# A change to a kernel

A Trainium2 kernel in raw Bass. Each change is traced through the code before it is run; then its result is given, and at the end why.

## The inputs

From the reference program:

~~~python
D_MODEL = 1024
BATCH = 1
SEQ = 256
DEPTH = 2
ROPE_THETA = 10000.0
NORM_EPS = 1e-6
Q_BLOCK = 128
MOBA_HEADS = 8
MOBA_HEAD_DIM = 64
MOBA_BLOCK = 256
MOBA_TOPK = 3
MOBA_Q_CHUNK = 32
DIFF_HEADS = 4
DIFF_HEAD_DIM = 64
DIFF_V_DIM = 2 * DIFF_HEAD_DIM
MOBA_W = MOBA_HEADS * MOBA_HEAD_DIM
DIFF_QK_W = DIFF_HEADS * 2 * DIFF_HEAD_DIM
DIFF_V_W = DIFF_HEADS * DIFF_V_DIM
EVEN_IN = 3 * MOBA_W + 2 * DIFF_QK_W + DIFF_V_W
EVEN_MIX = MOBA_W + DIFF_V_W
EVEN_SPLITS = (MOBA_W, 2 * MOBA_W, 3 * MOBA_W, 3 * MOBA_W + DIFF_QK_W, 3 * MOBA_W + 2 * DIFF_QK_W)
MLA_HEADS = 16
MLA_Q_RANK = 256
MLA_KV_RANK = 128
MLA_NOPE = 64
MLA_ROPE = 32
MLA_V = 64
ODD_IN = MLA_Q_RANK + MLA_KV_RANK + MLA_ROPE
ODD_MIX = MLA_HEADS * MLA_V
N_GROUPS = 4
EXPERTS_PER_GROUP = 8
N_EXPERTS = N_GROUPS * EXPERTS_PER_GROUP
EXPERT_TOPK = 2
EXPERT_FF = 256
N_EVEN = (DEPTH + 1) // 2
N_ODD = DEPTH // 2
kernel_name = "hybrid_moba_diffattn_mla_hiermoe"
_drawn_inputs = setup_inputs
def setup_inputs(seed: int = 0) -> dict:
    key = jax.random.key(seed)
    ks = jax.random.split(key, 32)
    D = D_MODEL
    def nrm(k, shape, scale):
        return jax.random.normal(k, shape, jnp.float32) * scale
    return {
        "x": nrm(ks[0], (BATCH, SEQ, D), 1.0),
        "attn_norm": 1.0 + nrm(ks[1], (DEPTH, D), 0.02),
        "ev_w_in": nrm(ks[2], (N_EVEN, D, EVEN_IN), D ** -0.5),
        "ev_lambda_q1": nrm(ks[3], (N_EVEN, DIFF_HEAD_DIM), 0.1),
        "ev_lambda_k1": nrm(ks[4], (N_EVEN, DIFF_HEAD_DIM), 0.1),
        "ev_lambda_q2": nrm(ks[5], (N_EVEN, DIFF_HEAD_DIM), 0.1),
        "ev_lambda_k2": nrm(ks[6], (N_EVEN, DIFF_HEAD_DIM), 0.1),
        "ev_subln": 1.0 + nrm(ks[7], (N_EVEN, DIFF_V_DIM), 0.02),
        "ev_w_out": nrm(ks[8], (N_EVEN, EVEN_MIX, D), EVEN_MIX ** -0.5),
        "od_w_in": nrm(ks[9], (N_ODD, D, ODD_IN), D ** -0.5),
        "od_q_norm": 1.0 + nrm(ks[10], (N_ODD, MLA_Q_RANK), 0.02),
        "od_kv_norm": 1.0 + nrm(ks[11], (N_ODD, MLA_KV_RANK), 0.02),
        "od_w_q_up": nrm(ks[12], (N_ODD, MLA_Q_RANK, MLA_HEADS * (MLA_NOPE + MLA_ROPE)), MLA_Q_RANK ** -0.5),
        "od_w_kv_up": nrm(ks[13], (N_ODD, MLA_KV_RANK, MLA_HEADS * (MLA_NOPE + MLA_V)), MLA_KV_RANK ** -0.5),
        "od_w_out": nrm(ks[14], (N_ODD, ODD_MIX, D), ODD_MIX ** -0.5),
        "ffn_norm": 1.0 + nrm(ks[15], (DEPTH, D), 0.02),
        "moe_w_group": nrm(ks[16], (DEPTH, D, N_GROUPS), D ** -0.5),
        "moe_b_group": nrm(ks[17], (DEPTH, N_GROUPS), 0.01),
        "moe_w_expert": nrm(ks[18], (DEPTH, D, N_EXPERTS), D ** -0.5),
        "moe_b_expert": nrm(ks[19], (DEPTH, N_EXPERTS), 0.01),
        "moe_w_gate": nrm(ks[20], (DEPTH, N_EXPERTS, D, EXPERT_FF), D ** -0.5),
        "moe_w_up": nrm(ks[21], (DEPTH, N_EXPERTS, D, EXPERT_FF), D ** -0.5),
        "moe_w_down": nrm(ks[22], (DEPTH, N_EXPERTS, EXPERT_FF, D), EXPERT_FF ** -0.5),
        "final_norm": 1.0 + nrm(ks[23], (D,), 0.02),
    }
def setup_inputs(seed=0):
    import zlib
    import numpy as np
    out = dict(_drawn_inputs(seed))
    spreads = {}
    factors = {'ev_lambda_q2': 8.0,
     'od_q_norm': 5.362,
     'od_kv_norm': 2.848,
     'moe_b_group': 3.764,
     'moe_b_expert': 3.341,
     'final_norm': 2.904}
    for name, (base, spread) in spreads.items():
        noise = np.random.default_rng([zlib.crc32(name.encode()), seed]).standard_normal(out[name].shape)
        drawn = base * np.exp(spread * noise) if base else spread * noise
        out[name] = __import__('jax').numpy.asarray(drawn.astype(out[name].dtype))
    for name, factor in factors.items():
        out[name] = (out[name] * factor).astype(out[name].dtype)
    return out
~~~

## The kernel

This version passes the check below. Parts that the changes do not touch are left out, as marked.

~~~python
import math
from contextlib import ExitStack
import concourse.bass as bass
from concourse import mybir
F32 = mybir.dt.float32
I32 = mybir.dt.int32
U32 = mybir.dt.uint32
ALU = mybir.AluOpType
ACT = mybir.ActivationFunctionType
AX = mybir.AxisListType
P = 128
EPS = 1e-6
BIG = 1e30
SLOTS = 32
LANES = 4
SLOTS_W = 5
def trunk(nc, x, attn_norm, ev_w_in, ev_lambda_q1, ev_lambda_k1, ev_lambda_q2, ev_lambda_k2, ev_subln, ev_w_out,
          od_w_in, od_q_norm, od_kv_norm, od_w_q_up, od_w_kv_up, od_w_out, ffn_norm, moe_w_group, moe_b_group,
          moe_w_expert, moe_b_expert, moe_w_gate, moe_w_up, moe_w_down, final_norm, rope_tab, out):
    _, S, D = x.shape
    T = S // P
    C = D // P
    LAYERS = attn_norm.shape[0]
    NG = moe_w_group.shape[2]
    NE = moe_w_expert.shape[2]
    EPG = NE // NG
    FF = moe_w_gate.shape[3]
    FC = FF // P
    QUARTS = NE // LANES
    HD = ev_lambda_q1.shape[1]
    HALF = HD // 2
    DV = ev_subln.shape[1]
    DH = ev_w_in.shape[2] // 512
    QR, KR = od_q_norm.shape[1], od_kv_norm.shape[1]
    ODN = od_w_in.shape[2]
    RR = ODN - QR - KR
    NH1 = 16
    QH = od_w_q_up.shape[2] // NH1
    NOPE = QH - RR
    LAM_INIT = 0.8 - 0.6 * math.exp(-0.3 * 0)
    SCALE = [HD ** -0.5, QH ** -0.5]
    assert T == 2 and C == 8 and FC == 2 and DH == 6 and QH == 96 and NE * 8 == S
    ctx = ExitStack()
    with ctx:
        def sb(name, shape, dt=F32):
            return ctx.enter_context(nc.sbuf_tensor(name, shape, dt))
        def sem(name):
            return ctx.enter_context(nc.semaphore(name))
        ps = [ctx.enter_context(nc.psum_tensor(f"ps{i}", [P, 512], F32)) for i in range(8)]
        UNIT = 2 * 2 * C * FF
        assert UNIT == LANES * FC * D
        weights = sb("weights", [P, SLOTS_W, UNIT])
        w_gu = weights[:, :, :].rearrange("p s (e k c f) -> p s e k c f", e=2, k=2, c=C)
        w_dn = weights[:, :, :].rearrange("p s (e c n) -> p s e c n", e=LANES, c=FC)
        GU_AT = [[0, 1], [3, 4]]
        DN_AT = 2
        stream_raw = [weights[:, 3, UNIT // 2 * h:UNIT // 2 * (h + 1)] for h in range(2)]
        qk_raw = weights[:, 4, :]
        kv_up_raw = weights[:, DN_AT, 0:P * NH1]
        qT0 = qk_raw[:, 0:8 * S].rearrange("p (b s) -> p b s", b=8)
# ... lines 61 to 64 left out
        hT = sb("hT", [P, C, S])
# ... lines 66 to 68 left out
        scr = sb("scr", [P, 3072])
        rot = [scr[:, 512 * i:512 * i + 512] for i in range(2)]
        tmp_cos, tmp_sin = scr[:, 1024:1536], scr[:, 1536:2048]
        prob = [scr[:, 384 * i:384 * i + 384] for i in range(4)]
        probT = [scr[:, 2048:2432], scr[:, 2432:2816], scr[:, 1536:1920]]
        junk = [scr[:, D * t:D * t + D] for t in range(T)]
        junk_late = [scr[:, 2 * D:3 * D], junk[1]]
        on = scr[:, 0:D]
        z1 = scr[:, 2048:2048 + T * ODN].rearrange("p (t n) -> p t n", t=T)
        xgT = scr[:, 0:C * P].rearrange("p (c s) -> p c s", c=C)
        ysb = scr[:, 0:D]
        hid = scr[:, 1024:1280].rearrange("p (c f) -> p c f", c=FC)
        hidT = scr[:, 1280:1536].rearrange("p (c s) -> p c s", c=FC)
        comb = scr[:, 1536:1792]
        pick = scr[:, 1792:2048].rearrange("p (t e s) -> p t e s", t=T, e=LANES)
        sil = scr[:, 1792:2048]
        pickg = scr[:, 2048:2304].rearrange("p (t e s) -> p t e s", t=T, e=LANES)
        kr_in = scr[:, 2880:3072].rearrange("p (t n) -> p t n", t=T)
        lamv = scr[:, 2816:3072].rearrange("p (k n) -> p k n", k=4)
        gain = sb("gain", [P, D])
        lat = gain
        cqT = lat[:, 0:2 * S].rearrange("p (c s) -> p c s", c=2)
# ... lines 91 to 93 left out
        ident = sb("ident", [P, P])
# ... lines 95 to 101 left out
        SMALLS = 4 + 3 + 2 * LAYERS
# ... lines 103 to 106 left out
        idx1 = sb("idx1", [P, NE])
        thr = sb("thr", [1, QUARTS, 8])
        before = sb("before", [1, QUARTS + 1, QUARTS])
# ... lines 110 to 126 left out
        ex2, den, w1, w2 = st[:, 126:128], st[:, 128:130], st[:, 130:132], st[:, 132:134]
        rt = scr[:, 1024:1024 + 6 * T * NE]
        lg, lge, routed, second = (rt[:, T * NE * k:T * NE * (k + 1)].rearrange("p (t e) -> p t e", t=T)
                                   for k in range(4))
        best = rt[:, 4 * T * NE:6 * T * NE].rearrange("p (t k e) -> p t k e", t=T, k=2)
        lgp = sb("lgp", [P, T, 8])[:, :, :]
        top = sb("top", [P, 2, T, 8])[:, :, :, :]
        where = sb("where", [P, 2, T, 8], U32)[:, :, :, :]
        lgg = sb("lgg", [P, T, NG])[:, :, :]
        other = sb("other", [P, T, NG])[:, :, :]
        pos = sb("pos", [P, T, NE])[:, :, :]
        gate = sb("gate", [P, T, NE])[:, :, :]
        exceeds = scr[0:1, 1024:1024 + 8 * QUARTS].rearrange("p (q m) -> p q m", m=8)
        cnt_ge = scr[0:1, 1408:1408 + (QUARTS + 1) * QUARTS].rearrange("p (k q) -> p k q", q=QUARTS)
        def bc(ap, shape, axis):
            for a in axis:
                ap = ap.unsqueeze(a)
            return ap.to_broadcast(shape)
        x_loaded = [sem("x0_loaded"), sem("x1_loaded")]
        smalls_loaded, w_in_first = sem("smalls_loaded"), [sem("w_in_first0"), sem("w_in_first1")]
        gcol_loaded = sem("gcol_loaded")
# ... lines 148 to 166 left out
        L2 = range(LAYERS)
# ... lines 168 to 183 left out
        q_roped, kv_evac, qrT_ready, qT_evac = sem("q_roped"), sem("kv_evac"), sem("qrT_ready"), sem("qT_evac")
        lg_ready = [sem(f"logits_ready{i}") for i in L2]
        gexp = [sem(f"group_exp{i}") for i in L2]
        eexp = [sem(f"expert_exp{i}") for i in L2]
        gmax_ready = [sem(f"group_max{i}") for i in L2]
        emax_ready = [sem(f"expert_max{i}") for i in L2]
        routed_ready = [sem(f"routed{i}") for i in L2]
        pos_ready = [sem(f"pos_ready{i}") for i in L2]
        hp_ready = [sem(f"hp_ready{i}") for i in L2]
        bounds_ready = [sem(f"bounds_ready{i}") for i in L2]
        pick_made = [sem(f"pick_made{i}") for i in L2]
        pick_ready = [sem(f"pick_ready{i}") for i in L2]
        xg_ready = [[sem(f"xg_ready{i}_{h}") for h in range(2)] for i in L2]
        xgT_a = [sem(f"xgT_act{i}") for i in L2]
        xgT_d = [sem(f"xgT_dve{i}") for i in L2]
        cT = [sem(f"comb_transposed{i}") for i in L2]
        comb_sb = [sem(f"comb_sb{i}") for i in L2]
        a_done = [sem(f"gate_up_done{i}") for i in L2]
        silu_done = [sem(f"silu_done{i}") for i in L2]
        hid_ready = [sem(f"hid_ready{i}") for i in L2]
        hidT_ready = [sem(f"hidT_ready{i}") for i in L2]
        hidT_sb = [sem(f"hidT_sb{i}") for i in L2]
        b_half = [sem(f"down_half{i}") for i in L2]
        b_done = [sem(f"down_done{i}") for i in L2]
        y_a = [sem(f"y_act{i}") for i in L2]
# ... lines 209 to 220 left out
        def value_products_at(s):
            return range(4 + 2 * s, 6 + 2 * s) if s < 2 else range(6 + s, 7 + s) if s < 10 else range(0)
# ... lines 223 to 240 left out
        NSTEP = 16
        def unit(layer, s):
            if not 0 <= s < NSTEP:
                return None
            if layer == 1 or s < 8:
                return s
            return 8 + (s - 9) // 2 if s % 2 else None
        def diff(layer, s):
            return layer == 0 and s >= 8
        def buffer_of(layer, u):
            return (u % 2, u - 1) if layer == 0 and u >= 8 else (u % 3, u - 2)
        WO_AT, WO_LOADS = [[0, 1], [1, 0]], [[3, 4], [6, 5]]
        FILL_FROM, FILLS = [12, 7], [7, 12]
        WO_BANK = [[0, 1, 6, 7], [2, 3, 6, 7]]
# ... lines 255 to 259 left out
        def jobs_of(eng, l, q):
            _, pair = nc.values_load_multi_w_load_instructions(
                bounds[0:1, l, bass.ds(q, 2)], engines=[eng.engine], min_val=0, max_val=8 * QUARTS)
            return pair
        def load_router(eng, l):
            eng.dma_start(wr[:, :, 0:NG], moe_w_group[l].rearrange("(p c) g -> p c g", c=C)).then_inc(wr_loaded, 16)
            eng.dma_start(wr[:, :, NG:], moe_w_expert[l].rearrange("(p c) g -> p c g", c=C)).then_inc(wr_loaded, 16)
        block = ctx.enter_context(nc.Block())
        @block.sync
        def _(sp):
            def load_stream(slot, dst, src):
                sp.dma_start(dst, src).then_inc(stream_loaded[slot], 16)
            def load_gu(l, q, part, parity, experts=range(2)):
                for e in experts:
                    for k, w in enumerate((gate_dram, up_dram)):
                        sp.dma_start(w_gu[:, GU_AT[parity][part], e, k].rearrange("p c f -> p (c f)"),
                                     w[l, q * LANES + 2 * part + e]).then_inc((gua_loaded, gub_loaded)[part][parity], 16)
            def load_down(l, q, parity):
                for e in range(LANES):
                    sp.dma_start(w_dn[:, DN_AT, e].rearrange("p c n -> p (c n)"), down_dram[l, q * LANES + e]
                                 ).then_inc(dn_loaded[parity], 16)
            w_in = ev_w_in[0].rearrange("(p c) n -> p c n", c=C)
            w_in_sb = [s.rearrange("p (c n) -> p c n", c=C) for s in stream_raw]
            def load_w_out(l, w, half, h):
                v = w[0].rearrange("(c p) n -> p c n", p=P)
                load_stream(h, stream_raw[h].rearrange("p (c n) -> p c n", c=C // 2), v[:, 4 * half:4 * half + 4, :])
# ... lines 286 to 310 left out
            def jobs_before(l, q):
                return sp.value_load(bounds[0:1, l, bass.ds(q, 1)], min_val=1, max_val=8 * QUARTS)
            def experts(l):
                sp.wait_ge(s_ready, NSTEP * l + NSTEP)
                load_gu(l, 1, 1, 1)
                sp.wait_ge(wo_ready, 4 * l + 4)
                load_gu(l, 1, 0, 1)
                sp.wait_ge(bounds_ready[l], 1)
                with sp.Fori(0, QUARTS // 2 - 1) as i:
                    for half in range(2):
                        q = 2 * i + 2 + half
                        before_last = jobs_before(l, q - 1)
                        sp.wait_ge(a_done[l], before_last)
                        load_gu(l, q, 0, half)
                        sp.wait_ge(b_done[l], before_last)
                        load_down(l, q - 1, 1 - half)
                        load_gu(l, q, 1, half)
                sp.wait_ge(b_done[l], jobs_before(l, QUARTS - 1))
                load_down(l, QUARTS - 1, 1)
            experts(0)
# ... lines 331 to 333 left out
            load_stream(1, stream_raw[1][:, 0:2 * QH * NH1].rearrange("p (c n) -> p c n", c=2),
                        od_w_q_up[0].rearrange("(c p) n -> p c n", p=P))
            sp.wait_ge(b_done[0], jobs_before(0, QUARTS))
            sp.dma_start(kv_up_raw, od_w_kv_up[0]).then_inc(kv_up_loaded, 16)
            load_gu(1, 0, 0, 0)
# ... lines 339 to 355 left out
        def _(pool):
            g = nc.gpsimd
            steps = [0]
            def then(ins):
                steps[0] += 1
                ins.then_inc(pool_step, 1)
                pool.wait_ge(pool_step, steps[0])
# ... lines 363 to 387 left out
            def scale_router(l):
                pool.wait_ge(wr_loaded, 32 * (l + 1))
                pool.wait_ge(early_loaded, 16 * 2)
                g.tensor_tensor(wr[:, :, :], wr[:, :, :], bc(gcol[:, 2 * l + 1, :], [P, C, NG + NE], [2]), ALU.mult
                                ).then_inc(wr_ready, 1)
            scale_router(0)
            pool.wait_ge(kr_evac, 2)
            g.tensor_copy(kT1[NOPE:QH, :, :], bc(krT[NOPE:QH, :], [RR, NH1, S], [1])).then_inc(kr_spread, 1)
            pool.wait_ge(kr_spread, 1)
            scale_router(1)
        @block.tensor
        def _(pe):
            mm, tr = nc.tensor.matmul, nc.tensor.transpose
            def keep_clock(products):
                for i in range(products):
                    mm(ps[6][:, :], ident[:, :], xs[:, 0, 0:512], start=True, stop=True)
            def transpose_x(n, t):
                if n == 0:
                    pe.wait_ge(x_loaded[t], 16)
                else:
                    pe.wait_ge(xr[n][t], 2)
                v = xs[:, t, :].rearrange("s (p c) -> s c p", c=C)
                for h in range(2):
                    for j in range(4):
                        i = tr(ps[2 * t + h][:, P * j:P * j + P], v[:, 4 * h + j, :], ident[:, :])
                    i.then_inc(xT_ready, 1)
# ... lines 414 to 445 left out
            def value_products(which):
                w = stream_raw[1].rearrange("p (c n) -> p c n", c=C)
                for k in which:
                    c, t = divmod(k, T)
                    m = mm(ps[2 + t][:, :], hT[:, c, P * t:P * t + P], w[:, c, :], start=(c == 0), stop=(c == C - 1),
                           skip_group_check=True)
                    if c == C - 1:
                        m.then_inc(z_ready, 1)
# ... lines 454 to 522 left out
            def out_product(l, t, n, c):
                w = stream_raw[WO_AT[l][c // 4]].rearrange("p (c n) -> p c n", c=4)
                return mm(ps[WO_BANK[l][2 * t + n]][:, :], oT[:, c, P * t:P * t + P],
                          w[:, c % 4, 512 * n:512 * n + 512], start=(c == 0), stop=(c == C - 1),
                          skip_group_check=True)
            def out_loaded(l, half):
                pe.wait_ge(stream_loaded[WO_AT[l][half]], 16 * WO_LOADS[l][half])
            def out_products_between(l, s):
                if s - FILL_FROM[l] in range(FILLS[l]):
                    c, n = divmod(s - FILL_FROM[l], 2)
                    if n == 0:
                        if c % 4 == 0:
                            out_loaded(l, c // 4)
                        pe.wait_ge(oT_evac, 6 * l + (4 if l == 0 else c + 1))
                    out_product(l, 0, n, c)
            def rest_of_half0(l):
                for i in range(FILLS[l], 8):
                    out_product(l, 0, i % 2, i // 2)
                pe.wait_ge(pT_evac, 12 * l + (12 if l == 0 else 16))
                for n in range(2):
                    for c in range(4):
                        out_product(l, 1, n, c)
# ... lines 545 to 564 left out
            def residual(t, n):
                mm(ps[2 * t + n][:, :], ident[:, :], xs[:, t, 512 * n:512 * n + 512], start=True, stop=False,
                   skip_group_check=True)
            def router_product(l, t):
                if t == 0:
                    pe.wait_ge(wr_ready, l + 1)
                pe.wait_ge(hT_ready, 6 * l + 4 + t + 1)
                pe.wait_ge(xT_act[l], t + 1)
                for c in range(C):
                    m = mm(ps[4 + t][:, 0:NG + NE], hT[:, c, P * t:P * t + P], wr[:, c, :],
                           start=(c == 0), stop=(c == C - 1))
                m.then_inc(lg_ready[l], 1)
            def transpose_latents(t):
                pe.wait_ge(zn_ready, t + 1)
                for c in range(2):
                    tr(ps[6][:, S * c + P * t:S * c + P * t + P], z1[:, t, P * c:P * c + P], ident[:, :])
                tr(ps[7][:, P * t:P * t + P], z1[:, t, QR:QR + KR], ident[:, :])
                tr(ps[7][0:QH, S + P * t:S + P * t + P], kr_in[:, t, :], ident[:, :]).then_inc(cT_ready, 1)
            def project1():
                pe.wait_ge(stream_loaded[0], 16 * 4)
# ... lines 585 to 632 left out
            def key_value_product(what, i, b):
                wkv = kv_up_raw.rearrange("p (h k d) -> p h k d", h=NH1, k=2)
                if what == "v":
                    t, n = divmod(i, 2)
                    m = mm(b[:, :], ckvT[:, P * t:P * t + P], wkv[:, 8 * n:8 * n + 8, 1, :], start=True, stop=True)
                else:
                    for r in range(2):
                        m = mm(b[0:NOPE, S * r:S * r + S], wkv[:, 2 * i + r, 0, :], ckvT, start=True, stop=True)
                m.then_inc(kvmm_ready, 1)
# ... lines 642 to 655 left out
            def experts(l):
                pe.wait_ge(bounds_ready[l], 1)
                pe.wait_ge(hp_ready[l], 2)
                with pe.Fori(0, QUARTS // 2) as i:
                    for half in range(2):
                        q = 2 * i + half
                        first, end = jobs_of(pe, l, q)
                        gen = 16 * LANES * (QUARTS // 2 * l + 1) + i * (16 * LANES)
                        with pe.Fori(first, end) as job:
                            pe.wait_ge(pick_ready[l], job + 1)
                            for c in range(C):
                                for t in range(T):
                                    m = mm(ps[4 + c // 4][:, P * (c % 4):P * (c % 4) + P], hp[:, t, P * c:P * c + P],
                                           pick[:, t].rearrange("p e s -> p (e s)"), start=(t == 0), stop=(t == 1))
                                if c % 4 == 3:
                                    m.then_inc(xg_ready[l][c // 4], 1)
                            for t in range(T):
                                m = tr(ps[7][:, 256 + P * t:256 + P * t + P], pickg[:, t].rearrange("p e s -> p (e s)"),
                                       ident[:, :])
                            m.then_inc(cT[l], 1)
                            pe.wait_ge(gua_loaded[half], gen)
                            pe.wait_ge(gub_loaded[half], gen)
                            pe.wait_ge(xgT_a[l], job + 1)
                            for c in range(C):
                                if c == 4:
                                    pe.wait_ge(xgT_d[l], job + 1)
                                for e in range(LANES):
                                    m = mm(ps[6][SLOTS * e:SLOTS * e + SLOTS, :], xgT[:, c, SLOTS * e:SLOTS * e + SLOTS],
                                           w_gu[:, GU_AT[half][e // 2], e % 2, :, c, :], start=(c == 0),
                                           stop=(c == C - 1))
                            m.then_inc(a_done[l], 1)
                            pe.wait_ge(hid_ready[l], job + 1)
                            for c in range(FC):
                                m = tr(ps[7][:, P * c:P * c + P], hid[:, c, :], ident[:, :])
                            m.then_inc(hidT_ready[l], 1)
                            pe.wait_ge(dn_loaded[half], gen)
                            pe.wait_ge(hidT_sb[l], job + 1)
                            for n in range(2):
                                for c in range(FC):
                                    for e in range(LANES):
                                        m = mm(ps[4 + n][SLOTS * e:SLOTS * e + SLOTS, :],
                                               hidT[:, c, SLOTS * e:SLOTS * e + SLOTS],
                                               w_dn[:, DN_AT, e, c, 512 * n:512 * n + 512], start=(c == 0),
                                               stop=(c == FC - 1))
                                m.then_inc((b_half, b_done)[n][l], 1)
                            pe.wait_ge(comb_sb[l], job + 1)
                            for n in range(2):
                                pe.wait_ge((y_a, y_d)[n][l], job + 1)
                                for t in range(T):
                                    m = mm(ps[2 * t + n][:, :], comb[:, P * t:P * t + P],
                                           ysb[:, 512 * n:512 * n + 512], start=False, stop=False,
                                           skip_group_check=True)
                                    if n == 1:
                                        m.then_inc((comb0_done, comb_done)[t][l], 1)
# ... lines 710 to 731 left out
        def _(act):
            A = nc.scalar.activation
# ... lines 734 to 747 left out
            def project0():
                for what, i in proj0:
# ... lines 750 to 754 left out
                    elif what == "T":
# ... lines 756 to 759 left out
                        if n % 3 == 0:
                            nc.scalar.copy(qT0[:, b0:b0 + 4, P * t:P * t + P], src).then_inc(qk_evac, 1)
                        else:
                            act.wait_ge(kzero, 1)
# ... lines 764 to 766 left out
            def attention(l):
                for s in range(NSTEP + 4):
# ... lines 769 to 776 left out
                    if u is not None:
                        act.wait_ge(pT_ready, 12 * l + u + 1)
                        buf, used = buffer_of(l, u)
                        if used >= 1:
                            act.wait_ge(pv_done, 12 * l + used)
                        nc.scalar.copy(probT[buf], ps[6 + u % 2][:, 0:3 * P]).then_inc(pT_evac, 1)
                    if l == 1 and s < len(late):
                        key_value_out(*late[s], ps[2 + s % 2])
# ... lines 785 to 799 left out
                    elif u is not None and u % 2:
                        act.wait_ge(pv_done, 12 * l + u + 1)
                        nc.scalar.copy(oT[:, u // 2, :], ps[u // 2 % 2][:, 0:S]).then_inc(oT_evac, 1)
            def project1():
                act.wait_ge(rstd_ready, 2 * 2 + T)
                def latents(t):
                    act.wait_ge(z1_ready, t + 1)
                    A(z1[:, t, :], ps[4 + t][:, 0:ODN], ACT.Identity, scale=rstd[:, t:t + 1]).then_inc(z1_sb, 1)
                    act.wait_ge(z1_sb, t + 1)
                    A(rot[t][:, 0:QR], z1[:, t, 0:QR], ACT.Square, accum_out=ss1[:, t, 0:1])
                    A(rot[t][:, QR:QR + KR], z1[:, t, QR:QR + KR], ACT.Square, accum_out=ss1[:, t, 1:2]
                      ).then_inc(ss1_ready, 1)
                def latent_root(t):
                    act.wait_ge(ms1_ready, t + 1)
                    A(rs1[:, t, :], ms1[:, t, :], ACT.Sqrt).then_inc(rs1_ready, 1)
                def latents_out(t):
                    act.wait_ge(cT_ready, t + 1)
                    for c in range(2):
                        A(cqT[:, c, P * t:P * t + P], ps[6][:, S * c + P * t:S * c + P * t + P], ACT.Identity,
                          scale=gq[:, c:c + 1])
                    A(ckvT[:, P * t:P * t + P], ps[7][:, P * t:P * t + P], ACT.Identity, scale=gkv[:, 0:1]
                      ).then_inc(cT_evac, 1)
                    nc.scalar.copy(krT[NOPE:QH, P * t:P * t + P], ps[7][NOPE:QH, S + P * t:S + P * t + P]
                                   ).then_inc(kr_evac, 1)
# ... lines 824 to 839 left out
            def key_value_out(what, i, b):
                act.wait_ge(kvmm_ready, kv_list.index((what, i)) + 1)
                if what == "v":
                    t, n = divmod(i, 2)
                    nc.scalar.copy(vh[:, t, 512 * n:512 * n + 512], b[:, :]).then_inc(kv_evac, 1)
                else:
                    nc.scalar.copy(kT1[0:NOPE, 2 * i:2 * i + 2, :].rearrange("p h s -> p (h s)"), b[0:NOPE, :]
                                   ).then_inc(kv_evac, 1)
            def route(l):
                act.wait_ge(gmax_ready[l], 1)
                A(lgg[:, :], lgg[:, :], ACT.Exp).then_inc(gexp[l], 1)
                act.wait_ge(emax_ready[l], 1)
                A(ex2, ex2, ACT.Exp).then_inc(eexp[l], 1)
            def experts(l):
                act.wait_ge(bounds_ready[l], 1)
                with act.Fori(0, QUARTS // 2) as i:
                    for half in range(2):
                        q = 2 * i + half
                        first, end = jobs_of(act, l, q)
                        with act.Fori(first, end) as job:
                            act.wait_ge(xg_ready[l][0], job + 1)
                            nc.scalar.copy(xgT[:, 0:4, :].rearrange("p c s -> p (c s)"), ps[4][:, :]
                                           ).then_inc(xgT_a[l], 1)
                            act.wait_ge(a_done[l], job + 1)
                            A(sil, ps[6][:, 0:FF], ACT.Silu).then_inc(silu_done[l], 1)
                            act.wait_ge(hidT_ready[l], job + 1)
                            nc.scalar.copy(hidT[:, :, :].rearrange("p c s -> p (c s)"), ps[7][:, 0:256]
                                           ).then_inc(hidT_sb[l], 1)
                            act.wait_ge(b_half[l], job + 1)
                            nc.scalar.copy(ysb[:, 0:512], ps[4][:, :]).then_inc(y_a[l], 1)
                A(spare, ones[:, 0:1], ACT.Sqrt)
                jobs = act.value_load(bounds[0:1, l, QUARTS:QUARTS + 1], min_val=1, max_val=8 * QUARTS)
                act.wait_ge(comb0_done[l], jobs)
                for n in range(2):
                    nc.scalar.copy(xs[:, 0, 512 * n:512 * n + 512], ps[n][:, :]).then_inc(xr[2 * l + 2][0], 1)
            def small(dst, src, **kw):
                act.dma_start(dst, src, **kw).then_inc(smalls_loaded, 16)
            act.dma_start(gcol[:, 0::2, :], attn_norm.rearrange("l (p c) -> p l c", c=C)).then_inc(gcol_loaded, 16)
            for dst, src in ((gcol[:, 1::2, :], ffn_norm.rearrange("l (p c) -> p l c", c=C)),
                             (rope[:, :, :], rope_tab.rearrange("(t p) f -> p t f", p=P))):
# ... lines 880 to 911 left out
        def _(dve):
            V = nc.vector
            links = [0]
            def link(ins):
                links[0] += 1
                ins.then_inc(chain, 1)
                dve.wait_ge(chain, links[0])
            def norm(n):
                if n == 0:
                    dve.wait_ge(gcol_loaded, 16)
                for t in range(T):
                    norm_tile(n, t)
# ... lines 924 to 938 left out
            def for_router(l, t):
                n = 2 * l + 1
                norm_tile(n, t)
                dve.wait_ge(rstd_ready, 2 * n + t + 1)
                if t == 0:
                    dve.wait_ge(gain_loaded, 16 * (l + 1))
                V.scalar_tensor_tensor(hp[:, t, :].rearrange("s (c p) -> s p c", c=C),
                                       xs[:, t, :].rearrange("s (p c) -> s p c", c=C), rstd[:, t:t + 1],
                                       gain[:, :].rearrange("s (p c) -> s p c", c=C), ALU.mult, ALU.mult
                                       ).then_inc(hp_ready[l], 1)
            def rotate(dst, src, cos, sin, width, h):
                a = tmp_cos[:, 0:width].rearrange("p (n k h) -> p n k h", k=2, h=h)
                b = tmp_sin[:, 0:width].rearrange("p (n k h) -> p n k h", k=2, h=h)
                V.tensor_tensor(a, src, cos, ALU.mult)
                link(V.tensor_tensor(b, src, sin, ALU.mult))
                V.tensor_tensor(dst[:, :, 0, :], a[:, :, 0, :], b[:, :, 1, :], ALU.subtract)
                return V.tensor_tensor(dst[:, :, 1, :], a[:, :, 1, :], b[:, :, 0, :], ALU.add)
            def project0():
# ... lines 957 to 962 left out
                for r, i in enumerate(rope_items):
# ... lines 964 to 977 left out
                    V.tensor_tensor(d[:, :, 0, :], a[:, :, 0, :], b[:, :, 1, :], ALU.subtract)
                    V.tensor_tensor(d[:, :, 1, :], a[:, :, 1, :], b[:, :, 0, :], ALU.add).then_inc(z_roped, 1)
            def attention(l):
                for s in range(NSTEP + 1):
                    if s < NSTEP:
# ... lines 983 to 990 left out
                        if s >= 4:
                            u4 = unit(l, s - 4)
                            dve.wait_ge(pT_ready, 12 * l + (u4 if u4 is not None else unit(l, s - 3)) + 1)
                        V.tensor_tensor_reduce(prob[k][:, 0:P], ps[4 + s % 2][:, 0:P], mask[:, P:2 * P], 1.0, -3.0 * BIG,
                                               ALU.add, ALU.max, mx[:, k, 0:1])
                        link(V.tensor_tensor_reduce(prob[k][:, P:3 * P], ps[4 + s % 2][:, P:3 * P], mask[:, 0:2 * P],
                                                    1.0, -3.0 * BIG, ALU.add, ALU.max, mx[:, k, 1:2]))
                        V.tensor_scalar(nm[:, k, :], mx[:, k, :], -SCALE[l], None, ALU.mult).then_inc(m_ready, 1)
                    if s >= 1:
                        j = s - 1
# ... lines 1001 to 1003 left out
                        if diff(l, j) and j % 2:
# ... lines 1005 to 1008 left out
                            V.scalar_tensor_tensor(prob[k0][:, P:3 * P], prob[k][:, P:3 * P], rs[:, k, 1:2],
                                                   prob[k0][:, P:3 * P], ALU.mult, ALU.add).then_inc(p_ready, 1)
                        else:
                            V.tensor_scalar(prob[k][:, 0:P], prob[k][:, 0:P], rs[:, k, 0:1], None, ALU.mult)
# ... lines 1013 to 1018 left out
            def add_residual(l):
                for t in range(T):
                    for n in range(2):
                        dve.wait_ge(wo_ready, 4 * l + 2 * t + n + 1)
                        v = xs[:, t, 512 * n:512 * n + 512]
                        V.tensor_tensor(v, v, ps[WO_BANK[l][2 * t + n]][:, :], ALU.add).then_inc(xr[2 * l + 1][t], 1)
                        if (t, n) == (1, 0):
                            for_router(l, 0)
                for_router(l, 1)
# ... lines 1028 to 1060 left out
            def route(l):
# ... lines 1062 to 1089 left out
                link(V.tensor_tensor(best, bc(idx[:, :], [P, T, 2, NE], [1, 1]), bc(where[:, 1, :, 0:2], [P, T, 2, NE], [3]),
                                     ALU.is_equal))
                V.tensor_tensor(routed, best[:, :, 0, :], best[:, :, 1, :], ALU.add).then_inc(routed_ready[l], 1)
                E3 = [P, T, NE]
                dve.wait_ge(gexp[l], 1)
# ... lines 1095 to 1104 left out
                link(V.tensor_reduce(cmax, ps[5][0:1, 2 * NE:3 * NE].rearrange("p (q e) -> p q e", e=LANES), AX.X,
                                     ALU.max))
                link(V.tensor_tensor(exceeds, bc(cmax, [1, QUARTS, 8], [2]), thr[:, :, :], ALU.is_gt))
                link(V.tensor_reduce(rnd, exceeds, AX.X, ALU.add))
                link(V.tensor_tensor(cnt_ge[:, :, :], before[:, :, :], bc(rnd, [1, QUARTS + 1, QUARTS], [1]), ALU.mult))
                with nc.allow_low_precision(reason="sums of small whole numbers"):
                    V.tensor_reduce(bounds[:, l, 0:QUARTS + 1], cnt_ge[:, :, :], AX.X, ALU.add
                                    ).then_inc(bounds_ready[l], 1)
                link(V.scalar_tensor_tensor(pos, ps[5][:, 0:2 * NE].rearrange("p (t e) -> p t e", t=T), 1.0, routed,
                                            ALU.add, ALU.mult))
            def experts(l):
                dve.wait_ge(bounds_ready[l], 1)
                with dve.Fori(0, QUARTS // 2) as i:
                    for half in range(2):
                        q = 2 * i + half
                        first, end = jobs_of(dve, l, q)
                        lanes = bass.ds(q * LANES, LANES)
                        with dve.Fori(first, end) as job:
                            for t in range(T):
                                m = V.tensor_tensor(pick[:, t], bc(idx1[:, 0:SLOTS], [P, LANES, SLOTS], [1]),
                                                    bc(pos[:, t, lanes], [P, LANES, SLOTS], [2]), ALU.is_equal)
                            m.then_inc(pick_made[l], 1)
                            dve.wait_ge(pick_made[l], job + 1)
                            for t in range(T):
                                m = V.tensor_tensor(pickg[:, t], pick[:, t], bc(gate[:, t, lanes], [P, LANES, SLOTS], [2]),
                                                    ALU.mult)
                            m.then_inc(pick_ready[l], 1)
                            V.tensor_scalar(pos[:, :, lanes], pos[:, :, lanes], -float(SLOTS), None, ALU.add)
                            dve.wait_ge(xg_ready[l][1], job + 1)
                            V.tensor_copy(xgT[:, 4:8, :].rearrange("p c s -> p (c s)"), ps[5][:, :]).then_inc(xgT_d[l], 1)
                            dve.wait_ge(cT[l], job + 1)
                            V.tensor_copy(comb, ps[7][:, 256:512]).then_inc(comb_sb[l], 1)
                            dve.wait_ge(silu_done[l], job + 1)
                            V.tensor_tensor(hid[:, :, :].rearrange("s c f -> s f c"),
                                            sil.rearrange("s (f c) -> s f c", c=FC),
                                            ps[6][:, FF:2 * FF].rearrange("s (f c) -> s f c", c=FC), ALU.mult
                                            ).then_inc(hid_ready[l], 1)
                            dve.wait_ge(b_done[l], job + 1)
                            V.tensor_copy(ysb[:, 512:1024], ps[5][:, :]).then_inc(y_d[l], 1)
                            dve.wait_ge(y_d[l], job + 1)
                jobs = dve.value_load(bounds[0:1, l, QUARTS:QUARTS + 1], min_val=1, max_val=8 * QUARTS)
                dve.wait_ge(comb_done[l], jobs)
                for n in range(2):
                    V.tensor_copy(xs[:, 1, 512 * n:512 * n + 512], ps[2 + n][:, :]).then_inc(xr[2 * l + 2][1], 1)
            link(V.memset(lgp, -BIG))
            norm(0)
            dve.wait_ge(smalls_loaded, 16 * SMALLS)
            for k in range(2):
                V.tensor_tensor_reduce(lamv[:, 2 * k, :], lamv[:, 2 * k, :], lamv[:, 2 * k + 1, :], 1.0, 0.0, ALU.mult,
                                       ALU.add, lsum[:, k:k + 1])
            V.tensor_scalar(gsub[:, :], gsub[:, :], 1.0 - LAM_INIT, None, ALU.mult).then_inc(lam_sum, 1)
            dve.wait_ge(lam_exp, 1)
            link(V.tensor_tensor(nlam, lexp[:, 1:2], lexp[:, 0:1], ALU.subtract))
# ... lines 1158 to 1166 left out
            for b in range(2):
                V.tensor_tensor(on[:, 512 * b:512 * b + 512].rearrange("p (i d) -> p i d", i=4),
                                ps[2 + b][:, :].rearrange("p (i d) -> p i d", i=4),
                                bc(rso[:, 4 * b:4 * b + 4], [P, 4, DV], [2]), ALU.mult).then_inc(on_ready, 1)
            add_residual(0)
            route(0)
# ... lines 1173 to 1185 left out
_INS = ["x", "attn_norm", "ev_w_in", "ev_lambda_q1", "ev_lambda_k1", "ev_lambda_q2", "ev_lambda_k2", "ev_subln",
# ... lines 1187 to 1189 left out
def kernel(**inputs):
# ... lines 1191 to 1194 left out
    pos = np.arange(seq, dtype=np.float32)[:, None]
# ... lines 1196 to 1203 left out
    for name in _INS:
        a = np.ascontiguousarray(inputs[name])
        arrays[f"in_{name}"] = a
        args.append(nc.dram_tensor(f"in_{name}", a.shape, mybir.dt.from_np(a.dtype), kind="ExternalInput").ap())
    arrays["rope_tab"] = tab
    args.append(nc.dram_tensor("rope_tab", tab.shape, F32, kind="ExternalInput").ap())
    args.append(nc.dram_tensor("out_y", tuple(inputs["x"].shape), F32, kind="ExternalOutput").ap())
# ... lines 1211 to 1214 left out
~~~

## The check

Each version is built for the chip and then run in the instruction-level simulator with its race detector on. The run must end, and the outputs must be finite and agree with the reference within bounds. A version can fail by a data race, a semaphore race, a deadlock, NaN or inf, wrong values, a read of memory that it has not written, or a refusal by the build. The simulator fills memory that was never written with NaN and refuses most reads of bytes that still belong to an earlier tile.

## Change 1, to the kernel above

~~~diff
--- before.py
+++ after.py
@@ -48,6 +48,7 @@
             return ctx.enter_context(nc.semaphore(name))
         ps = [ctx.enter_context(nc.psum_tensor(f"ps{i}", [P, 512], F32)) for i in range(8)]
         UNIT = 2 * 2 * C * FF
+        MAX_ROUNDS = S // SLOTS
         assert UNIT == LANES * FC * D
         weights = sb("weights", [P, SLOTS_W, UNIT])
         w_gu = weights[:, :, :].rearrange("p s (e k c f) -> p s e k c f", e=2, k=2, c=C)
@@ -78,6 +79,7 @@
         xgT = scr[:, 0:C * P].rearrange("p (c s) -> p c s", c=C)
         ysb = scr[:, 0:D]
         hid = scr[:, 1024:1280].rearrange("p (c f) -> p c f", c=FC)
+        hidT_kept = hT[:, :, :].rearrange("p c s -> p (c s)").rearrange("p (r n) -> p r n", r=MAX_ROUNDS)
         hidT = scr[:, 1280:1536].rearrange("p (c s) -> p c s", c=FC)
         comb = scr[:, 1536:1792]
         pick = scr[:, 1792:2048].rearrange("p (t e s) -> p t e s", t=T, e=LANES)
@@ -135,6 +137,7 @@
         lgg = sb("lgg", [P, T, NG])[:, :, :]
         other = sb("other", [P, T, NG])[:, :, :]
         pos = sb("pos", [P, T, NE])[:, :, :]
+        pos_d = scr[:, 2304:2304 + T * NE].rearrange("p (t e) -> p t e", t=T)
         gate = sb("gate", [P, T, NE])[:, :, :]
         exceeds = scr[0:1, 1024:1024 + 8 * QUARTS].rearrange("p (q m) -> p q m", m=8)
         cnt_ge = scr[0:1, 1408:1408 + (QUARTS + 1) * QUARTS].rearrange("p (k q) -> p k q", q=QUARTS)
@@ -190,9 +193,12 @@
         routed_ready = [sem(f"routed{i}") for i in L2]
         pos_ready = [sem(f"pos_ready{i}") for i in L2]
         hp_ready = [sem(f"hp_ready{i}") for i in L2]
+        pos_copied = sem("pos_copied")
         bounds_ready = [sem(f"bounds_ready{i}") for i in L2]
         pick_made = [sem(f"pick_made{i}") for i in L2]
         pick_ready = [sem(f"pick_ready{i}") for i in L2]
+        pickg_ready = [sem(f"pick_times_gate{i}") for i in L2]
+        hid_kept = [sem(f"hidT_kept{i}") for i in L2]
         xg_ready = [[sem(f"xg_ready{i}_{h}") for h in range(2)] for i in L2]
         xgT_a = [sem(f"xgT_act{i}") for i in L2]
         xgT_d = [sem(f"xgT_dve{i}") for i in L2]
@@ -669,10 +675,6 @@
                                            pick[:, t].rearrange("p e s -> p (e s)"), start=(t == 0), stop=(t == 1))
                                 if c % 4 == 3:
                                     m.then_inc(xg_ready[l][c // 4], 1)
-                            for t in range(T):
-                                m = tr(ps[7][:, 256 + P * t:256 + P * t + P], pickg[:, t].rearrange("p e s -> p (e s)"),
-                                       ident[:, :])
-                            m.then_inc(cT[l], 1)
                             pe.wait_ge(gua_loaded[half], gen)
                             pe.wait_ge(gub_loaded[half], gen)
                             pe.wait_ge(xgT_a[l], job + 1)
@@ -688,6 +690,12 @@
                             for c in range(FC):
                                 m = tr(ps[7][:, P * c:P * c + P], hid[:, c, :], ident[:, :])
                             m.then_inc(hidT_ready[l], 1)
+                        with pe.Fori(first, end) as job:
+                            pe.wait_ge(pickg_ready[l], job + 1)
+                            for t in range(T):
+                                m = tr(ps[6][:, P * t:P * t + P], pickg[:, t].rearrange("p e s -> p (e s)"),
+                                       ident[:, :])
+                            m.then_inc(cT[l], 1)
                             pe.wait_ge(dn_loaded[half], gen)
                             pe.wait_ge(hidT_sb[l], job + 1)
                             for n in range(2):
@@ -863,10 +871,16 @@
                             act.wait_ge(a_done[l], job + 1)
                             A(sil, ps[6][:, 0:FF], ACT.Silu).then_inc(silu_done[l], 1)
                             act.wait_ge(hidT_ready[l], job + 1)
-                            nc.scalar.copy(hidT[:, :, :].rearrange("p c s -> p (c s)"), ps[7][:, 0:256]
+                            nc.scalar.copy(hidT_kept[:, bass.ds(act.snap(job % MAX_ROUNDS), 1), :], ps[7][:, 0:256]
+                                           ).then_inc(hid_kept[l], 1)
+                        with act.Fori(first, end) as job:
+                            act.wait_ge(hid_kept[l], job + 1)
+                            nc.scalar.copy(hidT[:, :, :].rearrange("p c s -> p (c s)"),
+                                           hidT_kept[:, bass.ds(act.snap(job % MAX_ROUNDS), 1), :]
                                            ).then_inc(hidT_sb[l], 1)
                             act.wait_ge(b_half[l], job + 1)
                             nc.scalar.copy(ysb[:, 0:512], ps[4][:, :]).then_inc(y_a[l], 1)
+                            act.wait_ge(b_done[l], job + 1)
                 A(spare, ones[:, 0:1], ACT.Sqrt)
                 jobs = act.value_load(bounds[0:1, l, QUARTS:QUARTS + 1], min_val=1, max_val=8 * QUARTS)
                 act.wait_ge(comb0_done[l], jobs)
@@ -1112,6 +1126,12 @@
                                     ).then_inc(bounds_ready[l], 1)
                 link(V.scalar_tensor_tensor(pos, ps[5][:, 0:2 * NE].rearrange("p (t e) -> p t e", t=T), 1.0, routed,
                                             ALU.add, ALU.mult))
+                V.tensor_copy(pos_d, pos).then_inc(pos_copied, 1)
+            def one_hot(ranks, lanes):
+                for t in range(T):
+                    m = V.tensor_tensor(pick[:, t], bc(idx1[:, 0:SLOTS], [P, LANES, SLOTS], [1]),
+                                        bc(ranks[:, t, lanes], [P, LANES, SLOTS], [2]), ALU.is_equal)
+                return m
             def experts(l):
                 dve.wait_ge(bounds_ready[l], 1)
                 with dve.Fori(0, QUARTS // 2) as i:
@@ -1120,25 +1140,27 @@
                         first, end = jobs_of(dve, l, q)
                         lanes = bass.ds(q * LANES, LANES)
                         with dve.Fori(first, end) as job:
-                            for t in range(T):
-                                m = V.tensor_tensor(pick[:, t], bc(idx1[:, 0:SLOTS], [P, LANES, SLOTS], [1]),
-                                                    bc(pos[:, t, lanes], [P, LANES, SLOTS], [2]), ALU.is_equal)
-                            m.then_inc(pick_made[l], 1)
-                            dve.wait_ge(pick_made[l], job + 1)
-                            for t in range(T):
-                                m = V.tensor_tensor(pickg[:, t], pick[:, t], bc(gate[:, t, lanes], [P, LANES, SLOTS], [2]),
-                                                    ALU.mult)
-                            m.then_inc(pick_ready[l], 1)
+                            one_hot(pos, lanes).then_inc(pick_ready[l], 1)
+                            dve.wait_ge(pos_copied, l + 1)
                             V.tensor_scalar(pos[:, :, lanes], pos[:, :, lanes], -float(SLOTS), None, ALU.add)
                             dve.wait_ge(xg_ready[l][1], job + 1)
                             V.tensor_copy(xgT[:, 4:8, :].rearrange("p c s -> p (c s)"), ps[5][:, :]).then_inc(xgT_d[l], 1)
-                            dve.wait_ge(cT[l], job + 1)
-                            V.tensor_copy(comb, ps[7][:, 256:512]).then_inc(comb_sb[l], 1)
                             dve.wait_ge(silu_done[l], job + 1)
                             V.tensor_tensor(hid[:, :, :].rearrange("s c f -> s f c"),
                                             sil.rearrange("s (f c) -> s f c", c=FC),
                                             ps[6][:, FF:2 * FF].rearrange("s (f c) -> s f c", c=FC), ALU.mult
                                             ).then_inc(hid_ready[l], 1)
+                            dve.wait_ge(hid_ready[l], job + 1)
+                        with dve.Fori(first, end) as job:
+                            one_hot(pos_d, lanes).then_inc(pick_made[l], 1)
+                            dve.wait_ge(pick_made[l], job + 1)
+                            for t in range(T):
+                                m = V.tensor_tensor(pickg[:, t], pick[:, t], bc(gate[:, t, lanes], [P, LANES, SLOTS], [2]),
+                                                    ALU.mult)
+                            m.then_inc(pickg_ready[l], 1)
+                            V.tensor_scalar(pos_d[:, :, lanes], pos_d[:, :, lanes], -float(SLOTS), None, ALU.add)
+                            dve.wait_ge(cT[l], job + 1)
+                            V.tensor_copy(comb, ps[6][:, 0:256]).then_inc(comb_sb[l], 1)
                             dve.wait_ge(b_done[l], job + 1)
                             V.tensor_copy(ysb[:, 512:1024], ps[5][:, :]).then_inc(y_d[l], 1)
                             dve.wait_ge(y_d[l], job + 1)
~~~

### Trace

1. The hunks in order.
 - `MAX_ROUNDS = S // SLOTS` = 256/32 = 8.
 - `hidT_kept`: a view of `hT`, 2048 columns per partition, as 8 slots of 256.
 - `pos_d`: `scr[2304:2368]`, T*NE = 64 columns.
 - Semaphores: `pos_copied`, `pickg_ready`, `hid_kept`.
 - PE: the `pickg` transposes move from `ps[7][256:512]` to `ps[6][0:256]`, in a second `Fori`.
 - ACT: copy `ps[7]` to a kept slot, a second `Fori` copying the slot to `hidT`, and a new `b_done` wait.
 - DVE: `pos_d` copy, `one_hot`, phase A with a `hid_ready` wait, phase B with `pick` rebuilt from `pos_d`.

2. Counts. Jobs are numbered globally by `bounds`. Example: q=0 has jobs 0,1; q=1 has 2,3,4. Phase A of q=0 raises `pick_ready`, `a_done`, `hid_ready`, `hidT_ready` and `hid_kept` to 2; phase B raises `pick_made`, `pickg_ready`, `cT`, `comb_sb`, `b_done` and `y_d` to 2. Phase A of q=1 begins by waiting for 3. Every `job + 1` wait meets exactly one increment per job. At the last job N-1 both families reach N, the value read from `bounds[QUARTS]`.

3. Are two rounds of one quart ever in the same kept slot? `thr` has 8 thresholds, and an expert has at most 256 tokens, so at most 8 consecutive jobs: `job % 8` is distinct inside a quart. Jobs 5..12 take slots 5,6,7,0..4. The next quart's writes come after ACT's phase B reads on the same engine, with `b_done` waited for. The read is preceded by `act.wait_ge(hid_kept[l], job + 1)`, which closes the ACT write-then-read.

4. Is `hT` free while experts run? The last printed reader is `router_product`, on PE, ahead of the experts' matmuls. ACT writes a slot only after `hidT_ready`, a later PE instruction; matmuls complete in program order (the Trainium skill, TensorE page). The next norm's `transpose_x` waits for `xr[n][t]`; for t=0 this comes from ACT after its experts loop, so filling `hT` again follows the slot reads. The evacuation lines for `hT` are left out, but must follow those transposes to have data.

5. `pos_d` bytes. `pickg` ends at 2304 and `rt` ends at 1408, so neither touches 2304:2368. `probT[0]`, `z1` and `junk_late[0]` do cover it. Attention's `probT` precedes `wo_ready`, and hence route; `z1` is written from layer 1's projection, after experts(0). Could `junk_late` meet it? `square_sums` is left out; the router's norm must have produced `rstd` before `hp`, logits and route. For the next norm, t=0 data needs `comb0_done`, which needs `comb_sb`, issued by DVE after the last `pos_d` update. Nothing printed collides.

6. `pos_d` values. `link(...pos)` precedes `V.tensor_copy(pos_d, pos).then_inc(pos_copied, 1)`. The first job's phase A waits for `pos_copied` at l+1 before changing `pos`, so phase B starts from unshifted ranks. In phase A a job's shift of `pos` is followed by the `hid_ready` wait before the next `one_hot(pos)`. In phase B the shift is followed by the `cT` and `y_d` waits. Both copies step by -32 per job, so round r gives the same `pick` in both phases.

7. `pick` against `sil`, both 1792:2048. Phase A job 0: `pick` is written, PE reads it for `ps[4]`, `ps[5]`, then `a_done` lets ACT write `sil`; DVE reads `sil` after `silu_done`. The added `dve.wait_ge(hid_ready[l], job + 1)` stands before the next `pick` write. In phase B ACT writes no `sil`; DVE writes `pick`, waits for `pick_made`, and makes `pickg`. The next quart's `sil` needs `a_done`, beyond `pick_ready` from DVE. Ordered.

8. PE removed its mid-job `cT` transposes and end-of-job waits from phase A. What guards `ps[4]`, `ps[5]` for job 1? PE waited for `xgT_a` and `xgT_d` of job 0 before and inside gate/up, so both readers are done. `xgT` is overwritten only after job 1's `xg_ready`, which follows job 0's gate/up on PE. Phase B's down product writes those banks after the same waits.

9. `ps[6]`. Job 1's gate/up waits for `xgT_a` = 2, an ACT copy after silu 0, before writing any element. Its DVE guard is less direct: `pick_ready` = 2, which PE awaited at job 1's start, follows the `hid_ready` wait of job 0. Both readers are finished. In phase B, `pickg_ready` comes from DVE after the last `hid` product, itself after `silu_done`, so the `cT` transposes find the bank idle. DVE copies `ps[6][0:256]` after `cT`; the next transposes await a later `pickg_ready`, and the next quart's gate/up comes after the `comb_sb` wait. No accumulation is open there.

10. `ps[7][0:256]`. Job 1's `hid` transposes await `hid_ready` = 2, which needs `silu_done` = 2, issued by ACT after its copy of job 0. The bank is free. `hid` itself is rewritten only after `a_done` = 2, later on PE than job 0's transposes.

11. `hidT`, `ysb`, `comb` in phase B. `hidT` is rewritten after the new `act.wait_ge(b_done[l], job + 1)`, so the down products have read it. Does ACT overwrite `ysb[0:512]` under a comb product? It awaits the next `b_half`, behind those products on PE. DVE's half awaits the next `b_done`, and `comb` awaits the next `cT`; both close. The next quart's `xgT`, sharing `ysb`'s bytes, awaits `xg_ready`, also behind them.

12. Weights. SP reloads the first gate/up slot of a parity after `a_done` reaches all jobs of q-2; phase A is then finished and phase B reads only slot 2. `load_down` follows `b_done` of the quart before. Phase B of q=1 waits for `dn_loaded[1]`, whose load needs only q=0's `b_done`: no cycle. `gen` is unchanged and no wait on `gua_loaded` remains after the last `a_done`.

13. Legality. ACT and DVE may read PSUM; the kept slots are fp32 in SBUF with unit step. The copy pairs `[P, 1, 256]` with `[P, 256]`, equal element counts; whether the builder accepts that and `snap(job % MAX_ROUNDS)` as a range inside 8 is not settled by the printed lines. `first, end` serve two `Fori`s, and the second relies on them keeping their values. The Trainium skill does not say on these. New memory is only views.

14. Weighed: the riskiest new access is the reuse of `ps[6]` for `cT`, closed by `pe.wait_ge(pickg_ready[l], job + 1)` together with DVE's `silu_done` wait. Every other alias has an ordering chain. What remains is builder acceptance of the dynamic slot and shape. The forecast is a pass.

Verdict before the run: it passes the check (chance of passing: 80 in 100).

### Result

The version failed with a data race.

~~~text
RaceCondition: Single-core race (core 0)
WRITE(pos) without proper synchronization with prior op READ(pos) which is DVE instruction #233, but this WRITE is only synchronized with DVE instructions through #232.
Prior Instruction I-3068 : DVE TensorTensor out=[dt.float32@scr_set+1792:[[3072, 128], [1, 128]]] in=[dt.float32@idx1_set:[[32, 128], [0, 4], [1, 32]], dt.float32@pos_set:R[DVE_tmp_3071][[64, 128], [1, 4], [0, 32]]] op=AluOpType.is_equal 
Current Instruction I-3081 : DVE TensorScalarPtr wait:S[pos_copied]>=1 out=[dt.float32@pos_set:R[DVE_tmp_3071][[64, 128], [32, 2], [1, 4]]] in=[dt.float32@pos_set:R[DVE_tmp_3071][[64, 128], [32, 2], [1, 4]], -32] op0=AluOpType.add reverse0=False op1=AluOpType.bypass reverse1=False apply_transpose=False is_tensor_scalar_addr=False is_scalar_tensor_tensor=False is_tensor_tensor_scan=False negate_second_output=False 
~~~

## Trying a fix

The message names DVE instruction #233, I-3068, `is_equal` writing `pick` at scr+1792 and reading `pos`: the t=0 half of `one_hot(pos, lanes)`. The later WRITE is I-3081, the -32 shift of `pos`. Its wait, `pos_copied` >= 1, covers DVE only through #232, and the copy into `pos_d` that raises it stands before `one_hot`. So both halves of `one_hot` may still read `pos` when the shift writes. The change removed the `pick_made` wait that stood between them. A repair must have the shift wait for the job's own one-hot. `pick_ready` is now raised by its last instruction, once per job, so a DVE wait for `job + 1` serves without another semaphore. In phase B, `pick_made` already stands between the reads of `pos_d` and its shift.

~~~diff
--- before.py
+++ after.py
@@ -1142,4 +1142,5 @@
                         with dve.Fori(first, end) as job:
                             one_hot(pos, lanes).then_inc(pick_ready[l], 1)
+                            dve.wait_ge(pick_ready[l], job + 1)
                             dve.wait_ge(pos_copied, l + 1)
                             V.tensor_scalar(pos[:, :, lanes], pos[:, :, lanes], -float(SLOTS), None, ALU.add)
~~~

The new wait puts both reads of `pos` before the shift, and the `pos_copied` wait stays for the copy. It needs only the increment of the `one_hot` issued just before it, so it adds no deadlock cycle, and no count changes. The following job's read of `pos` remains behind `hid_ready`. What could still surface is a second race later in the split loops, chiefly around `hidT_kept` or `pos_d`, whose earlier users are partly unprinted; the printed chains close. Chance of passing: 86 in 100.

The patched version passed the check.

The run confirms that the wait on `pick_ready` closes the reported race and that no second fault stops this check; the patched version was not run on a chip. The patch cures the fault and keeps the whole split into two phases. The shift could instead stand right behind the existing `silu_done` wait, which also follows PE's wait on `pick_ready`; that form was not run.

## Why change 1 failed

The deciding rule is the check's: a DVE write needs a wait or an explicit drain that covers an earlier DVE read of the same bytes, and a wait on an instruction issued before that read does not cover it. Before the change, `dve.wait_ge(pick_made[l], job + 1)` protected the shift of `pos`.

Harm on a chip is unclear and not run. The Trainium skill's VectorE page reports stale same-engine reads after writes, which is the opposite order from a write after a read.

The trace in hindsight. Step 6 left the gap, though its sentences hold. It says that "The first job's phase A waits for `pos_copied` at l+1 before changing `pos`", which orders the write after the copy's read only. It then checks `hid_ready` between the shift and the next `one_hot(pos)`, the opposite direction. It never asks what holds the shift back until the same job's `one_hot` has read `pos`.

Step 1 did not list `dve.wait_ge(pick_made[l], job + 1)` as a wait lost from between the read and the shift, though the diff shows it going with the removed block. Phase B keeps that wait before the `pos_d` shift, and the contrast gives the fault away.

Step 14's "Every other alias has an ordering chain" does not cover the read and the write of `pos`, which is no alias. Step 13's open points, the `snap` slot and the copy shapes, are not faults under this check: the patched version still has them.

To carry over. When a change removes or moves a wait, list the accesses of the same bytes it stood between, and check that a remaining wait before the later one implies that the earlier one has completed. It may count the earlier access itself or something ordered after it, on the same engine or through another, but not an instruction issued before it.
